# A change to a kernel

A Trainium2 kernel in raw Bass. Each change is traced through the code before it is run; then its result is given, and at the end why.

## The inputs

From the reference program:

~~~python
D_MODEL = 1024
BATCH = 1
SEQ = 256
DEPTH = 1
SSD_EXPAND = 2
SSD_D_INNER = SSD_EXPAND * D_MODEL
SSD_HEAD_DIM = 64
SSD_HEADS = SSD_D_INNER // SSD_HEAD_DIM
SSD_GROUPS = 4
SSD_HEADS_PER_GROUP = SSD_HEADS // SSD_GROUPS
SSD_STATE = 128
SSD_CONV = 4
SSD_CHUNK = 128
SSD_CONV_CH = SSD_D_INNER + 2 * SSD_GROUPS * SSD_STATE
SSD_DT_MIN = 0.001
SSD_DT_MAX = 0.1
DA_HEAD_DIM = 64
DA_HEADS = D_MODEL // (2 * DA_HEAD_DIM)
DA_V_DIM = 2 * DA_HEAD_DIM
DA_WIDTH = DA_HEADS * 2 * DA_HEAD_DIM
Q_BLOCK = 128
N_BRANCH = 2
D_FF = 2816
EPS = 1e-6
IN_SIZES = [SSD_D_INNER, SSD_CONV_CH, SSD_HEADS, DA_WIDTH, DA_WIDTH, DA_WIDTH, N_BRANCH * D_MODEL]
D_IN_PROJ = sum(IN_SIZES)
IN_SPLITS = np.cumsum(IN_SIZES)[:-1].tolist()
ROPE_THETA = 10000.0
BLOCK = 128
HEAD_DIM = 64
SWA_HEADS = 8
SWA_KV_HEADS = 2
SWA_GROUP = SWA_HEADS // SWA_KV_HEADS
WINDOW = 128
MLA_HEADS = 8
MLA_NOPE_DIM = 64
MLA_ROPE_DIM = 32
MLA_V_DIM = 64
MLA_QK_DIM = MLA_NOPE_DIM + MLA_ROPE_DIM
def setup_inputs(seed=0):
    out = dict(first_inputs(seed))
    for name, value in second_inputs(seed + 1).items():
        if name != "x":
            out[name + "_2"] = value
    return out
def setup_inputs(seed=0):
    import zlib
    import numpy as np
    out = dict(_drawn_inputs(seed))
    spreads = {}
    factors = {'gate_b': 8.0,
     'ssd_conv_b': 3.617,
     'ffn2_post_g': 3.24,
     'mix_norm_g_2': 8.0,
     'swa_sinks_2': 61.656,
     'q_norm_g_2': 8.0,
     'kv_norm_g_2': 8.0,
     'ffn_norm_g_2': 5.275,
     'final_norm_g_2': 8.237}
    for name, (base, spread) in spreads.items():
        noise = np.random.default_rng([zlib.crc32(name.encode()), seed]).standard_normal(out[name].shape)
        drawn = base * np.exp(spread * noise) if base else spread * noise
        out[name] = __import__('jax').numpy.asarray(drawn.astype(out[name].dtype))
    for name, factor in factors.items():
        out[name] = (out[name] * factor).astype(out[name].dtype)
    return out
~~~

## The kernel

This version passes the check below. Parts that the changes do not touch are left out, as marked.

~~~python
import math
from contextlib import ExitStack
import numpy as np
import concourse.bass as bass
from concourse import mybir
ALU = mybir.AluOpType
ACT = mybir.ActivationFunctionType
AX = mybir.AxisListType
F32 = mybir.dt.float32
F32R = mybir.dt.float32r
BF16 = mybir.dt.bfloat16
P = 128
D = 1024
# ... lines 14 to 20 left out
SSD_INNER, SSD_GROUPS, SSD_HEADS, SSD_P, SSD_N = 2048, 4, 32, 64, 128
HPG = SSD_HEADS // SSD_GROUPS
GW = HPG * SSD_P
# ... lines 24 to 136 left out
class Steps:
    def __init__(self, eng, sem):
        self.eng, self.sem, self.n = eng, sem, 0
    def inc(self, ins):
        self.n += 1
        ins.then_inc(self.sem, 1)
        return self.n
    def wait(self):
        self.eng.wait_ge(self.sem, self.n)
    def link(self, ins):
        self.inc(ins)
        self.wait()
def program(nc, w, out):
    with ExitStack() as ctx:
# ... lines 151 to 163 left out
        SCAN = nc.alloc_sbuf_tensor_at("SCAN", [P, 2048], F32, offset=nc.sbuf_base - 2 * 4 * 1024)
        BUF1 = sb("BUF1", [P, NT, 2048])
        BUF2 = sb("BUF2", [P, NT, 2048])
        QK = sb("QK", [P, 8, 2, TOK])
        V = sb("V", [P, NT, D])
        GAIN = sb("GAIN", [P, 2048])
        SCR = sb("SCR", [P, 3072])
# ... lines 171 to 176 left out
        SS = sb("SS", [P, 16])
        RS = sb("RS", [P, 16])
        DT = sb("DT", [P, 6, 64])
        EX = sb("EX", [P, 2, NT, SSD_HEADS])
        SM = sb("SM", [P, 40])
        ACC = ctx.enter_context(nc.psum_tensor("ACC", [P, 4, 512], F32))
        PS = [ACC[:, i, :] for i in range(4)]
# ... lines 184 to 188 left out
        IDENT, UPTO, AFTER = tab("ident"), tab("upto"), tab("after")
# ... lines 190 to 193 left out
        DECAY = [SCR[:, 1024 * n:1024 * (n + 1)].rearrange("p (h l) -> p h l", h=HPG) for n in (1, 0)]
        CUM = DT[:, 4, :]
        XDT, XDEC, STATE, Y = (SCAN[:, 512 * n:512 * n + 512] for n in range(4))
        T1, B0 = SCR[:, 2048:2560], SCR[:, 2560:3072]
# ... lines 198 to 216 left out
        PT2 = [REST[:, 768:1152], GAIN[:, 1536:1920]]
# ... lines 218 to 223 left out
        SQT = GAIN[:, 0:1024].rearrange("p (j t) -> p j t", j=4)
        SKT = GAIN[:, 1024:1536].rearrange("p (j t) -> p j t", j=2)
# ... lines 226 to 236 left out
        gain_loaded, gpre_loaded, tile_half = map(sem, ("gain_loaded", "pre_gain_loaded", "first_tile_of_pair"))
        chunk_half = sem("chunk_half")
        act_steps, dve_steps, pool_steps = sem("act_steps"), sem("dve_steps"), sem("pool_steps")
        rstd_ok, xn_ok, xn_turned, xt_hi, xt_lo = map(sem, ("rstd_ok", "xn_ok", "xn_turned", "xt_hi", "xt_lo"))
# ... lines 241 to 245 left out
        gate_ok, h_ready, hT_hi, hT_lo = map(sem, ("gate_ok", "hidden_ready", "hidden_hi", "hidden_lo"))
        rs_turned, rsb_ok = sem("row_factors_turned"), sem("row_factors_spread")
        low_kept, gate_sum, gate_scaled, gate_silu, up_sum, hidden_ok = map(
            sem, ("low_parts_kept", "gate_sums", "gate_scaled", "gate_silu", "up_sums", "hidden_products"))
        y_sq, y_rs, h_done = map(sem, ("y_squares", "y_rstd", "h_done"))
        out_ok, out_act, out_gained = sem("out_ok"), sem("out_scaled_by_act"), sem("out_gained")
        end_half, last_half = sem("last_unit_first_columns"), sem("last_rows_halves")
        conv_1, conv_done, conv_silu, x_turned, x_kept = map(
            sem, ("conv_first_tap", "conv_done", "conv_silu", "x_turned", "x_kept"))
        dt_raw, z_kept, qkv_kept = map(sem, ("dt_raw", "z_kept", "qkv_kept"))
        dt_low, dt_sum, dt_turned, beside_lo = map(sem, ("dt_low_kept", "dt_sum", "dt_turned", "beside_unit_half"))
        cum_kept, cum_stored, cum_spread = sem("cum_rows_kept"), sem("cum_rows_stored"), [
            sem(f"cum_rows_spread{n}") for n in range(2)]
        dt_abs, dt_exp, a_ok, cums, cums_exp, cum_cols = map(
# ... lines 260 to 265 stand in the diff
        lam_dot, lam_exp, lam_ok = map(sem, ("lam_dot", "lam_exp", "lam_ok"))
        scores, s_ready, p_exp, attn_ok, p_turned, p_kept, pv, o_kept, o_sq, o_rs, o_ok = map(
            sem, ("scores", "scores_masked", "probs", "attn_ok", "probs_turned", "probs_kept", "pv", "o_kept",
                  "o_squares", "o_rstd", "o_ok"))
        g_logit, gates_ok, merged, acc_read = map(sem, ("gate_logits", "gates_ok", "merged", "acc_read"))
        proj_kept, lat_rs, lat_ok, lat_turned, lat_hi, lat_lo, q_kept, kv_kept = map(
            sem, ("proj_kept", "lat_rstd", "lat_ok", "lat_turned", "lat_hi", "lat_lo", "q_kept", "kv_kept"))
        swa_roped, kdup_ok, swa_turned, swa_kept, mla_roped, kcat_ok, g2_kept, mla_turned, mla_kept = map(
            sem, ("swa_roped", "kdup_ok", "swa_turned", "swa_kept", "mla_roped", "kcat_ok", "gate2_kept",
                  "mla_turned", "mla_kept"))
        sc2, s2_ready, p2_exp, p2_normed, p2_turned, p2_kept, pv2, o2_hi, o2_lo, den_ok = map(
# ... lines 277 to 283 left out
        def score_bank(q):
            return 7 if q < SWA_HEADS and q % 2 else 4
        def g2_bank(n, t):
            return (2, 0, 2, 0)[n] + t
        def x_turned_at(t, k):
            if t == 0 and k < 4:
                return PS[(6, 7, 2, 3)[k]][:, 0:P]
            return PS[{(0, 1): 0, (1, 0): 1, (1, 1): 6}[t, k // 4]][:, k % 4 * P:(k % 4 + 1) * P]
# ... lines 292 to 298 stand in the diff
            return (2 if n == 1 else 4) + t
# ... lines 300 to 306 stand in the diff
        @block.sync
        def _(sp):
            def load(c, src, wide, at=0, total=None):
                s = slot(c)
                rows = src.shape[0] // P
                total = total or wide
                if c >= RING:
                    sp.wait_ge(w_used, c - RING + 1)
# ... lines 315 to 393 left out
        def _(act):
            own = Steps(act, act_steps)
            splits = iter(range(U_END))
            def split_hi():
# ... lines 398 to 402 left out
                nc.scalar.activation(WH[:, s, 0:n], RAW[:, s, 0:n], ACT.Copy).then_inc(w_hi, 1)
            def rsqrt(dst, src, n, signal, eps_scale=1.0 / D):
                own.wait()
                own.link(nc.scalar.activation(dst, src, ACT.Ln, scale=eps_scale, bias=EPS))
                nc.scalar.activation(dst, dst, ACT.Exp, scale=-0.5).then_inc(signal, 1)
                act.wait_ge(signal, n)
            def ln_exp():
                nc.scalar.preload_act_table_set("natural_log_exp_and_others")
            def h_rstd(n, t):
# ... lines 412 to 420 left out
                nc.scalar.activation(RS[:, t:t + 1], RS[:, t:t + 1], ACT.Exp, scale=-0.5).then_inc(rstd_ok, 1)
            def xn_hi(n, t):
                for q in range(2):
                    act.wait_ge(xn_turned, 4 * n + 2 * t + q + 1)
                    nc.scalar.activation(XTH[:, 4 * q:4 * q + 4, t * P:(t + 1) * P],
                                         PS[6 + q][:].rearrange("p (k c) -> p k c", k=4), ACT.Copy).then_inc(xt_hi, 1)
            def chunk_tile(a, b, t):
                act.wait_ge(w_used, b + 1) if t else act.wait_ge(chunk_half, CHUNK[a] + 1)
            def ffn(f, u0):
                n0 = FF_STEPS * f
                def low_parts(j, n):
# ... lines 432 to 435 left out
                    nc.scalar.activation(LOW[n], TOP[:, bank:bank + 2, TOK:2 * TOK], ACT.Copy).then_inc(low_kept, 1)
# ... lines 437 to 439 left out
                def hidden_hi(j):
                    act.wait_ge(hidden_ok, (FF_STEPS - 1) * f + j)
                    if j == FF_STEPS - 1:
                        nc.scalar.activation(LASTH, US.rearrange("p (k c) -> p k c", k=4), ACT.Copy).then_inc(hT_hi, 1)
                    else:
                        nc.scalar.activation(KTH[:, half_of(j)], US, ACT.Copy).then_inc(hT_hi, 1)
                c = u0 + FF_AT["a", 0]
                for t in range(NT):
                    chunk_tile(c, c + 1, t)
                    act.wait_ge(rstd_ok, 4 * f + t + 1)
                    nc.scalar.activation(SG[:, t, :], PS[4 + t][:, 0:256], ACT.Silu,
                                         scale=RS[:, t:t + 1]).then_inc(gate_ok, 1)
                split_hi()
                act.wait_ge(h_turned, f + 1)
                nc.scalar.activation(KTH[:, half_of(0)], PS[3], ACT.Copy).then_inc(hT_hi, 1)
# ... lines 455 to 468 left out
            def y_rstd(m, unit, t, half):
                act.wait_ge(w_used, unit + 1) if t else act.wait_ge(tile_half, HALF[unit - 1])
                own.wait()
                nc.scalar.activation(XN[:, t, :], ACC[:, 2 * t:2 * t + 2, :].rearrange("p b c -> p (b c)"),
                                     ACT.Square, accum_out=SS[:, 8 + t:9 + t]).then_inc(y_sq, 1)
# ... lines 474 to 509 left out
            def kt_hi(n, prev_unit, scale=1.0):
                act.wait_ge(k_turned, n + 1)
                act.wait_ge(w_used, prev_unit)
                nc.scalar.activation(KTH[:, half_of(n)], PS[7][:], ACT.Copy, scale=scale).then_inc(k_hi, 1)
# ... lines 514 to 546 left out
            def second_unit_hi():
                next(splits)
                for h in range(2):
                    act.wait_ge(second_loaded[h], 32)
                    a = slice(h * 1024, (h + 1) * 1024)
                    nc.scalar.activation(WH[:, 1, a], RAW[:, 1, a], ACT.Copy).then_inc(w_hi if h else second_hi, 1)
            act.dma_start(IDENT, w["tables"][:, 0:P]).then_inc(ident_loaded, 16)
# ... lines 554 to 573 left out
            def z_silu(n, a, b):
                for t in range(NT):
                    chunk_tile(a, b, t)
                    nc.scalar.activation(BUF2[:, t, n * 512:(n + 1) * 512], PS[z_bank(n, t)][:], ACT.Silu).then_inc(z_kept, 1)
            for m, (kind, n, h) in enumerate(XZ):
                c = U_XZ + m
                if kind == "x":
                    if n == 6:
                        act.wait_ge(cums, 1)
                        nc.scalar.activation(CUMT[:], PS[3][0:2 * SSD_HEADS, P:2 * P], ACT.Copy).then_inc(cum_kept, 1)
# ... lines 584 to 595 left out
                    act.wait_ge(conv_done, n + 1)
# ... lines 597 to 609 left out
                else:
                    split_hi()
                    act.wait_ge(w_used, c + 1)
                    nc.scalar.activation(DT_LOW, PS[7][0:SSD_HEADS, TOK:2 * TOK], ACT.Copy).then_inc(dt_low, 1)
                    own.inc(nc.scalar.activation(DT[:, 5, 0:32], ROWS[:, ROW["a_log"]:ROW["a_log"] + 32], ACT.Exp))
# ... lines 615 to 623 left out
            nc.scalar.activation(EX[:].rearrange("p a t h -> p (a t h)"), PS[3][:, 0:128], ACT.Exp).then_inc(cums_exp, 1)
            def qkv(u):
                n = u - U_QKV
                split_hi()
                if n == 13:
                    for t in range(NT):
                        chunk_tile(U_GATE0, U_GATE0 + 1, t)
                        nc.scalar.activation(BUF1[:, t, 0:512], PS[gate_bank(0, t)][:], ACT.Copy).then_inc(gate0_kept, 1)
                elif n == 12:
                    pass
                elif n < 8:
                    act.wait_ge(w_used, u + 1)
                    nc.scalar.activation(QK[:, 2 * (n % 4):2 * (n % 4) + 2, n // 4, :],
                                         PS[q_bank(n)][:].rearrange("p (f t) -> p f t", f=2),
                                         ACT.Copy).then_inc(qkv_kept, 1)
                elif n % 2:
                    for t in range(NT):
# ... lines 641 to 646 stand in the diff
                if r < 8:
                    g, c = divmod(r, 2)
                    act.wait_ge(cum_spread[r % 2], 16 * (r // 2 + 1))
                    E = DECAY[r % 2]
                    for e in range(HPG):
                        ins = nc.scalar.activation(E[:, e, :], E[:, e, :], ACT.Relu, scale=-1.0,
                                                   bias=CUM[:, c * 32 + g * HPG + e:c * 32 + g * HPG + e + 1])
                    own.link(ins)
# ... lines 655 to 670 stand in the diff
                if h:
                    act.wait_ge(p_turned, h)
                    nc.scalar.activation(PT, PS[6][:, 0:384], ACT.Copy).then_inc(p_kept, 1)
                if h < 8:
                    if h:
                        split_hi()
                    if h < 7:
                        kt_hi(h + 1, U_SSDW + h)
                    act.wait_ge(s_ready, h + 1)
                    for m in range(2):
                        for i, ks in enumerate((slice(0, P), slice(P, 3 * P))):
                            n = 2 * i + m
                            ins = nc.scalar.activation(SMAP[:, m, ks], SMAP[:, m, ks], ACT.Exp, scale=0.125,
                                                       bias=SM[:, 4 + n:5 + n], accum_out=SM[:, 8 + n:9 + n])
                            if i == 0:
                                own.inc(ins)
                        ins.then_inc(p_exp, 1)
                if h:
                    act.wait_ge(o_kept, h)
                    for i in range(NT):
                        own.wait()
                        own.inc(nc.scalar.activation(SQJ[:, i * P:(i + 1) * P], XN[:, i, (h - 1) * P:h * P], ACT.Square,
                                                     accum_out=SS[:, i * 8 + h - 1:i * 8 + h]))
            split_hi()
            rsqrt(RS[:], SS[:], 1, o_rs, 1.0 / P)
# ... lines 696 to 713 left out
            def latent_squares(c0, rank, ss):
                for t in range(NT):
                    own.inc(nc.scalar.activation(V[:, t, 0:rank], PROJ[:, t, c0:c0 + rank], ACT.Square,
                                                 scale=rank ** -0.5, accum_out=SS[:, ss + t:ss + t + 1]))
            def heads_hi(p):
# ... lines 719 to 723 left out
                nc.scalar.activation(KTH[:, (p % 4) * TOK:(p % 4 + 1) * TOK], PS[6][:, 0:TOK], ACT.Copy).then_inc(o2_hi, 1)
            def latent_hi(name, banks, last):
                for j, (bank, k) in enumerate(banks):
                    ins = nc.scalar.activation(KTH[:, j * TOK:(j + 1) * TOK], PS[bank][:, k * TOK:(k + 1) * TOK], ACT.Copy,
# ... lines 728 to 730 left out
            def uq_keep(n):
                act.wait_ge(w_used, U_UQ + n + 1)
                for t in range(NT):
                    nc.scalar.activation(QM[:, t, 4 * n:4 * n + 4, :].rearrange("p h c -> p (h c)"),
                                         PS[2 - 2 * n + t][:, 0:384], ACT.Copy).then_inc(q_kept, 1)
            def swa_keep(r):
                act.wait_ge(swa_turned, r + 1)
                dst = GAIN[:, r * 512:(r + 1) * 512]
                nc.scalar.activation(dst, PS[(6, 7, 6)[r]][:], ACT.Copy).then_inc(swa_kept, 1)
# ... lines 740 to 744 left out
            def kv_keep(t):
                act.wait_ge(w_used, U_UKV + 1) if t else act.wait_ge(kv_half, 1)
                for h in range(2):
                    nc.scalar.activation(V[:, t, h * 512:(h + 1) * 512], PS[2 * t + h][:], ACT.Copy).then_inc(kv_kept, 1)
            for q in range(6):
                if q % 2:
                    for t in range(NT):
                        chunk_tile(U_IN2 + q - 1, U_IN2 + q, t)
                        nc.scalar.activation(PROJ[:, t, q // 2 * 512:q // 2 * 512 + IN2_W[q // 2]],
                                             PS[in2_bank(q // 2, t)][:, 0:IN2_W[q // 2]], ACT.Copy).then_inc(proj_kept, 1)
# ... lines 755 to 791 left out
            def mla_keep(r):
                act.wait_ge(mla_turned, r + 1)
                nc.scalar.activation(QK[0:MLA_QK, r, :, :], PS[7][0:MLA_QK, :].rearrange("p (a t) -> p a t", a=2),
                                     ACT.Copy).then_inc(mla_kept, 1)
            for q in range(18):
# ... lines 797 to 822 left out
                if 1 <= q <= 16:
# ... lines 824 to 826 left out
                    nc.scalar.activation(PT2[(q - 1) % 2], PS[5][:, 0:384], ACT.Copy).then_inc(p2_kept, 1)
# ... lines 828 to 841 left out
            nc.scalar.activation(RS[:, 1:2], RS[:, 1:2], ACT.Exp, scale=-0.5).then_inc(rstd_ok, 1)
            act.wait_ge(rstd_ok, NT * 6)
            act.wait_ge(out_gained, 1)
            nc.scalar.activation(XN[:, 1, 0:512], XN[:, 1, 0:512], ACT.Copy, scale=RS[:, 1:2]).then_inc(out_act, 1)
        @block.gpsimd
        def _(pool):
            def gain(name, n=1):
                pool.dma_start(GAIN[:, 0:n * D], w[name].partition_broadcast(P)).then_inc(gain_loaded, 16)
# ... lines 850 to 856 left out
            pool.dma_start(XDT[:, 0:256], w["lam"].partition_broadcast(P)).then_inc(lam_loaded, 16)
# ... lines 858 to 861 left out
            def spread_cum(r):
# ... lines 863 to 866 left out
                elif r:
                    pool.wait_ge(ssd_y, r - 1)
# ... lines 869 to 871 left out
            for r in range(8):
# ... lines 873 to 877 left out
                if r:
                    pool.wait_ge(ys_ok, r)
                skip = ROWS[:, ROW["skip"] + g * HPG:ROW["skip"] + (g + 1) * HPG]
                nc.gpsimd.tensor_tensor(Y.rearrange("p (h c) -> p h c", h=HPG),
                                        BUF1[:, c, g * GW:(g + 1) * GW].rearrange("p (h c) -> p h c", h=HPG),
                                        skip.unsqueeze(2).to_broadcast([P, HPG, SSD_P]), ALU.mult).then_inc(skip_ok, 1)
            pool.wait_ge(ys_ok, 8)
# ... lines 885 to 912 left out
        def _(dve):
            own = Steps(dve, dve_steps)
            tt, ts, stt = nc.vector.tensor_tensor, nc.vector.tensor_scalar, nc.vector.scalar_tensor_tensor
# ... lines 916 to 951 left out
            def ffn(f, u0):
# ... lines 953 to 955 left out
                def sums(j, n, dst):
                    dve.wait_ge(low_kept, 2 * ((FF_STEPS - 1) * f + j - 1) + n + 1)
                    bank = 2 - 2 * n
                    tt(by_block(dst), TOP[:, bank:bank + 2, 0:TOK], LOW[n], ALU.add).then_inc((gate_sum, up_sum)[n], 1)
# ... lines 960 to 1005 left out
            def residual(m, t):
                dve.wait_ge(y_rs, NT * post_no[m] + t + 1)
                own.wait()
                stt(H[:, t, :], TB, RS[:, 8 + t:9 + t], H[:, t, :],
                    ALU.mult, ALU.add).then_inc(h_done, 1)
# ... lines 1011 to 1023 left out
            def add_h(m, unit, t):
                dve.wait_ge(tile_half, HALF[unit - 1]) if t == 0 else dve.wait_ge(w_used, unit + 1)
                for h in range(2):
                    s = H[:, t, h * 512:(h + 1) * 512]
                    ins = tt(s, PS[2 * t + h][:], s, ALU.add)
                    ins.then_inc(h_done, 1) if h else own.inc(ins)
# ... lines 1030 to 1125 left out
            def step_sizes(c):
                dve.wait_ge(dt_low, 1)
                tt(DT_SUM, PS[7][0:SSD_HEADS, 0:TOK], DT_LOW, ALU.add).then_inc(dt_sum, 1)
                dve.wait_ge(dt_turned, 1)
                bias = ROWS[:, ROW["dt_bias"]:ROW["dt_bias"] + 32].unsqueeze(1).to_broadcast([P, NT, 32])
                tt(DT[:, 0, :].rearrange("p (t h) -> p t h", t=NT),
                   PS[7][:, 0:NT * SSD_HEADS].rearrange("p (t h) -> p t h", t=NT), bias, ALU.add).then_inc(dt_raw, 1)
                dve.wait_ge(dt_raw, 1)
                stt(DT[:, 1, :], DT[:, 0, :], -1.0, DT[:, 0, :], ALU.mult, ALU.min).then_inc(dt_abs, 1)
                own.link(ts(DT[:, 0, :], DT[:, 0, :], 0.0, None, ALU.max))
                dve.wait_ge(lam_loaded, 16)
                lam = XDT[:, 0:256].rearrange("p (a b c) -> p a b c", a=2, b=2)
                T1L = T1[:, 0:128].rearrange("p (a c) -> p a c", a=2)
                own.link(tt(T1L, lam[:, :, 0, :], lam[:, :, 1, :], ALU.mult))
                nc.vector.tensor_reduce(SM[:, 36:38], T1L, AX.X, ALU.add).then_inc(lam_dot, 1)
                split_lo()
            def decay_rates():
                dve.wait_ge(dt_exp, 1)
                e, y, z, q = DT[:, 1, :], DT[:, 2, :], DT[:, 3, :], DT[:, 4, :]
                own.link(ts(y, e, 2.0, None, ALU.add))
                own.link(nc.vector.reciprocal(y, y))
                own.link(tt(y, y, e, ALU.mult))
                own.link(tt(z, y, y, ALU.mult))
                own.link(ts(q, z, 1.0 / 15, None, ALU.mult))
                for d in (13, 11, 9, 7, 5, 3):
                    own.link(stt(q, q, 1.0 / d, z, ALU.add, ALU.mult))
                own.link(stt(q, q, 1.0, y, ALU.add, ALU.mult))
                own.link(stt(DT[:, 2, :], q, 2.0, DT[:, 0, :], ALU.mult, ALU.add))
                stt(DT[:, 3, :].rearrange("p (t h) -> p t h", t=NT), DT[:, 2, :].rearrange("p (t h) -> p t h", t=NT), -1.0,
                    DT[:, 5, 0:32].unsqueeze(1).to_broadcast([P, NT, 32]), ALU.mult, ALU.mult).then_inc(a_ok, 1)
                dve.wait_ge(lam_exp, 1)
                own.link(tt(SM[:, 38:39], SM[:, 37:38], SM[:, 36:37], ALU.subtract))
                ts(SM[:, 39:40], SM[:, 38:39], -LAM_INIT, None, ALU.add).then_inc(lam_ok, 1)
                dve.wait_ge(lam_ok, 1)
                own.link(ts(ROWS[:, ROW["dt_bias"]:ROW["dt_bias"] + 8], ROWS[:, ROW["sinks"]:ROW["sinks"] + 8], -1.0, None, ALU.mult))
            for m, (kind, n, h) in enumerate(XZ):
# ... lines 1162 to 1165 left out
                if kind == "x":
                    dve.wait_ge(conv_1, n + 1)
                    for back in (1, 2, 3):
                        for f in range(2):
                            j = GC["conv_w"] + (CONV_K - 1 - back) * XBC_TILES + 2 * n + f
                            dst = CONV[:, f * TOK + back:(f + 1) * TOK]
                            ins = stt(dst, PS[n % 2][:, f * TOK:(f + 1) * TOK - back], COLS[:, j:j + 1], dst,
                                      ALU.mult, ALU.add)
                            if back == 3 and f == 1:
                                ins.then_inc(conv_done, 1)
                            else:
                                own.inc(ins)
# ... lines 1178 to 1184 left out
            dve.wait_ge(x_turned, 9)
            nc.vector.tensor_copy(B0, PS[6][:]).then_inc(x_kept, 1)
            dve.wait_ge(cums, 1)
            nc.vector.tensor_copy(CUM, PS[3][:, 0:64]).then_inc(cum_cols, 1)
            dve.wait_ge(cums_exp, 1)
            dve.wait_ge(gain_loaded, 32)
            def by_head(ap):
# ... lines 1192 to 1197 stand in the diff
                    g, c = divmod(r, 2)
                    xs = BUF1[:, c, g * GW:(g + 1) * GW]
                    hs = slice(c * 32 + g * HPG, c * 32 + (g + 1) * HPG)
                    if r:
                        dve.wait_ge(ssd_y, r)
                    own.link(tt(by_head(XDT), by_head(xs), heads_bc(DT[:, 2, hs]), ALU.mult))
# ... lines 1204 to 1222 stand in the diff
                    dve.wait_ge(ssd_cbm, r + 1)
# ... lines 1224 to 1239 stand in the diff
                nc.vector.tensor_copy(XN[:, :, h * P:(h + 1) * P],
                                      PS[6][:, 0:256].rearrange("p (i c) -> p i c", i=NT)).then_inc(o_kept, 1)
            dve.wait_ge(ys_ok, 8)
            for h in range(9):
                if h < 8:
                    dve.wait_ge(scores, h + 1)
                    if h:
                        own.wait()
                    f = -8.0 * slopes[h]
                    for m in range(2):
                        own.inc(stt(SMAP[:, m, :], tab("dist"), f, PS[4 + m][:, 0:384], ALU.mult, ALU.add))
                    own.wait()
                    own.inc(nc.vector.tensor_reduce(SM[:, 0:2], SMAP[:, :, 0:P], AX.X, ALU.max))
                    own.link(nc.vector.tensor_reduce(SM[:, 2:4], SMAP[:, :, P:3 * P], AX.X, ALU.max))
# ... lines 1254 to 1258 left out
                if h < 8:
                    dve.wait_ge(p_exp, 2 * (h + 1))
                    own.link(nc.vector.reciprocal(SM[:, 12:16], SM[:, 8:12]))
                    own.link(ts(SM[:, 16:20], SM[:, 12:16], SM[:, 39:40], None, ALU.mult))
                    if h:
                        dve.wait_ge(p_turned, h)
                    own.inc(ts(ATT[:, 0:P], SMAP[:, 0, 0:P], SM[:, 12:13], None, ALU.mult))
                    own.link(ts(ATT[:, P:3 * P], SMAP[:, 0, P:3 * P], SM[:, 14:15], None, ALU.mult))
                    own.inc(stt(ATT[:, 0:P], SMAP[:, 1, 0:P], SM[:, 17:18], ATT[:, 0:P], ALU.mult, ALU.add))
                    stt(ATT[:, P:3 * P], SMAP[:, 1, P:3 * P], SM[:, 19:20], ATT[:, P:3 * P], ALU.mult,
                        ALU.add).then_inc(attn_ok, 1)
# ... lines 1270 to 1274 left out
            for p in range(2):
                for t in range(NT):
                    o4 = XN[:, t, p * 512:(p + 1) * 512].rearrange("p (h c) -> p h c", c=P)
                    tt(o4, o4, RS[:, t * 8 + 4 * p:t * 8 + 4 * p + 4].unsqueeze(2).to_broadcast([P, 4, P]),
# ... lines 1279 to 1282 left out
            def first_merge(gates, b, signal):
                t, cols = b // 2, slice((b % 2) * 512, (b % 2 + 1) * 512)
                tt(V[:, t, cols], PS[b][:], gates[:, t, cols], ALU.mult).then_inc(signal, 1)
            def second_merge(m, gates, unit):
                def product(b):
                    g = slice(D + (b % 2) * 512, D + (b % 2) * 512 + 512)
                    if m:
                        own.inc(stt(MB[:, b, :], gates[:, b // 2, g], 1.0, PS[b][:], ALU.add, ALU.mult))
                    else:
                        own.inc(tt(MB[:, b, :], PS[b][:], gates[:, b // 2, g], ALU.mult))
                def add(b):
                    v = (BUF2 if m else V)[:, b // 2, (b % 2) * 512:(b % 2 + 1) * 512]
                    tt(v, v, MB[:, b, :], ALU.add).then_inc(merged, 1)
# ... lines 1296 to 1298 left out
                for b in range(2):
                    product(b)
                    own.wait()
                    add(b)
# ... lines 1303 to 1312 left out
            for n in range(4):
# ... lines 1314 to 1318 left out
                for t in range(NT):
                    if n:
                        chunk_tile(gate_unit(n), gate_unit(n) + 1, t)
                    tt(BUF1[:, t, cols], PS[gate_bank(n, t)][:] if n else BUF1[:, t, cols], GAIN[:, cols],
                       ALU.add).then_inc(g_logit, 1)
# ... lines 1324 to 1338 left out
            def rope(x, cos, sin, heads, half, signal):
# ... lines 1340 to 1351 left out
                tt(x2, x2, t[2], ALU.add).then_inc(signal, 1)
            def latent_scale(c0, rank, ss, n):
                dve.wait_ge(lat_rs, n)
                for t in range(NT):
                    a = PROJ[:, t, c0:c0 + rank]
                    ins = ts(a, a, RS[:, ss + t:ss + t + 1], None, ALU.mult)
                    own.inc(ins) if t == 0 else ins.then_inc(lat_ok, 1)
# ... lines 1359 to 1386 left out
            def key_cat():
                dve.wait_ge(kv_kept, 4)
                nc.vector.tensor_copy(KM[:, :, :, 0:NOPE],
                                      V[:].rearrange("p t (h c) -> p t h c", h=MLA_HEADS)[:, :, :, 0:NOPE]).then_inc(kcat_ok, 1)
            def branch_merge(t):
                dve.wait_ge(g2_kept, 4)
                dve.wait_ge(w_used, U_OSWA + 2) if t else dve.wait_ge(tile_half, HALF[U_OSWA])
                for h in range(2):
                    a = BUF2[:, t, h * 512:(h + 1) * 512]
                    stt(a, a, 1.0, PS[2 * t + h][:], ALU.add, ALU.mult).then_inc(acc_read, 1)
# ... lines 1397 to 1451 left out
            stt(XN[:, 0, :], H[:, 0, :], RS[:, 0:1], GAIN[:, 0:D], ALU.mult, ALU.mult).then_inc(out_ok, 1)
            for h in range(2):
                dve.wait_ge(w_used, U_END) if h else dve.wait_ge(end_half, 1)
                a = slice(h * 512, (h + 1) * 512)
                tt(H[:, 1, a], PS[2 + h][:], H[:, 1, a], ALU.add).then_inc(last_half, 1)
                dve.wait_ge(last_half, h + 1)
                tt(XN[:, 1, a], H[:, 1, a], GAIN[:, a], ALU.mult).then_inc(out_gained, 1)
            dve.wait_ge(rstd_ok, NT * 6)
            dve.wait_ge(out_gained, 2)
            ts(XN[:, 1, 512:1024], XN[:, 1, 512:1024], RS[:, 1:2], None, ALU.mult).then_inc(out_ok, 1)
        @block.tensor
        def _(pe):
            mm = nc.tensor.matmul
# ... lines 1465 to 1525 left out
            def first_half(c, banks, free=None):
                pe.wait_ge(w_lo, c + 1)
                for t in range(NT):
                    if free:
                        free(t)
                    ins = half(c, 0, t, banks[t])
                ins.then_inc(w_used, 1)
            def second_half(c, banks):
                pe.wait_ge(w_lo, c + 1)
                half(c, 1, 0, banks[0]).then_inc(chunk_half, 1)
                half(c, 1, 1, banks[1]).then_inc(w_used, 1)
# ... lines 1537 to 1722 left out
            def idle_products(n):
                for _ in range(n):
                    mm(PS[5][:, 0:TOK], XN[:, 0, 0:P], XN[:, 0, 0:TOK], start=True, stop=True)
# ... lines 1726 to 1733 left out
            def turn_x(n):
# ... lines 1735 to 1737 left out
                for f in range(2):
                    for t in range(NT):
                        ins = nc.tensor.transpose(PS[6 + n % 2][:, f * TOK + t * P:f * TOK + (t + 1) * P],
                                                  XSIL[:, f * TOK + t * P:f * TOK + (t + 1) * P], IDENT)
                ins.then_inc(x_turned, 1)
            for m, (kind, n, h) in enumerate(XZ):
                c = U_XZ + m
                if kind == "x":
                    if n > 1:
                        pe.wait_ge(conv_done, n - 1)
# ... lines 1748 to 1754 left out
                elif n and h:
                    second_half(c, (z_bank(n, 0), z_bank(n, 1)))
                elif n == 1:
                    half(c, 0, 1, z_bank(1, 1)).then_inc(w_used, 1)
                elif n:
                    first_half(c, (4, 5), lambda t: pe.wait_ge(z_kept, 1 + t if n == 2 else 5 + t))
                if (kind, n, h) == ("x", 5, 0):
                    pe.wait_ge(a_ok, 1)
                    pe.wait_ge(z_kept, 4)
                    for k, tri in enumerate((UPTO, AFTER)):
                        for v in range(NT):
                            mm(PS[3][:, k * 64 + v * 32:k * 64 + (v + 1) * 32], tri, DT[:, 3, v * 32:(v + 1) * 32],
                               start=True, stop=True)
                    mm(PS[3][0:2 * SSD_HEADS, P:2 * P], DT[:, 3, :], UPTO, start=True, stop=True).then_inc(cums, 1)
                if (kind, n, h) == ("x", 11, 0):
                    pe.wait_ge(conv_silu, 10)
                    pe.wait_ge(x_kept, 7)
                    for g in range(SSD_GROUPS):
                        ins = nc.tensor.transpose(PS[6][:, g * P:(g + 1) * P], BT[:, g, 0:P], IDENT)
                    ins.then_inc(x_turned, 1)
            def qkv(u):
                n = u - U_QKV
                if n < 8:
                    if n == 0:
                        pe.wait_ge(conv_done, 11)
                    elif n == 1:
                        pe.wait_ge(z_kept, 8)
                    else:
                        pe.wait_ge(qkv_kept, n - 1)
# ... lines 1784 to 1792 stand in the diff
            u = U_QKV + 1
            for r in range(9):
                if r < 8:
                    g, c = divmod(r, 2)
                    if r:
                        pe.wait_ge(ssd_cbm, r)
                    mm(PS[2][:, 0:P], BT[:, g, c * P:(c + 1) * P], CT[:, g, c * P:(c + 1) * P], start=True,
                       stop=True).then_inc(ssd_cb, 1)
                if r:
# ... lines 1802 to 1830 stand in the diff
                if h == 8:
                    pe.wait_ge(s_ready, 8)
                    pe.wait_ge(w_lo, gate_unit(1) + 1)
                    half(gate_unit(1), 0, 0, gate_bank(1, 0))
                if h:
                    pe.wait_ge(attn_ok, h)
                    if h >= 2:
                        pe.wait_ge(o_kept, h - 1)
                    for b in range(3):
                        ins = nc.tensor.transpose(PS[6][:, b * P:(b + 1) * P], ATT[:, b * P:(b + 1) * P], IDENT)
                    ins.then_inc(p_turned, 1)
                if h < 8:
                    if h:
                        pe.wait_ge(s_ready, h)
                    for m in range(2):
                        ms = slice(m * 64, (m + 1) * 64)
                        mm(PS[4 + m][:, 0:P], QK[ms, h, 0, 0:P], QK[ms, h, 1, 0:P], start=True, stop=True)
                        ins = mm(PS[4 + m][:, P:3 * P], QK[ms, h, 0, P:TOK], QK[ms, h, 1, :], start=True, stop=True)
# ... lines 1849 to 1851 left out
                if h:
                    pe.wait_ge(p_kept, h)
                    vs = slice((h - 1) * P, h * P)
                    mm(PS[6][:, 0:P], PT[:, 0:P], V[:, 0, vs], start=True, stop=True)
                    mm(PS[6][:, P:2 * P], PT[:, P:2 * P], V[:, 0, vs], start=True, stop=False)
                    mm(PS[6][:, P:2 * P], PT[:, 2 * P:3 * P], V[:, 1, vs], start=False, stop=True).then_inc(pv, 1)
                if h < 8:
                    if h < 7:
                        if h % 2:
                            pe.wait_ge(ys_ok, h + 3)
                        turn_rows(h + 1, BUF2, 2 * (h + 1))
                    pe.wait_ge(k_lo, h + 1)
                    if h == 0:
                        pe.wait_ge(y_gated, 8)
                        pe.wait_ge(gate0_kept, 2)
                    rows(U_SSDW + h, h == 0, h == 7, half=h % 2)
            for n in range(1, 4):
# ... lines 1869 to 1878 left out
                if n > 1:
                    first_half(gate_unit(n), (gate_bank(n, 0), gate_bank(n, 1)), attention_rows if n == 3 else None)
                second_half(gate_unit(n) + 1, (gate_bank(n, 0), gate_bank(n, 1)))
            pe.wait_ge(acc_read, 4)
            def first_merged():
                pe.wait_ge(merged, 1)
                turn_tile(12, V, 0, 0)
            by_pairs(8, U_DAW, XN, ready=lambda s: pe.wait_ge(o_ok, s + 1), turned=True, then=first_merged)
            by_pairs(12, U_WOUT, V, ready=lambda s: pe.wait_ge(merged, (1, 3, 2, 4)[s]), turned=True)
# ... lines 1888 to 1891 left out
            def turn_latent(bank, c0, tiles):
                for k in range(tiles):
                    for t in range(NT):
                        ins = nc.tensor.transpose(PS[bank][:, k * TOK + t * P:k * TOK + (t + 1) * P],
                                                  PROJ[:, t, c0 + k * P:c0 + (k + 1) * P], IDENT)
# ... lines 1897 to 1949 left out
            def pair_scores(q):
# ... lines 1951 to 1956 left out
                for ps, qt, kt in heads:
                    mm(ps[:, P:3 * P], qt[:, P:TOK], kt[:, :], start=True, stop=True).then_inc(sc2, 1)
            def head_scores(q):
# ... lines 1960 to 1964 left out
                mm(PS[4][:, P:3 * P], qt[:, P:TOK], kt[:, :], start=True, stop=True).then_inc(sc2, 1)
# ... lines 1966 to 1998 left out
            first_half(U_IN2 + 4, (4, 5), lambda t: pe.wait_ge(proj_kept, t + 1))
# ... lines 2000 to 2089 left out
            by_pairs(16, U_OUT2, BUF2, ready=lambda s: pe.wait_ge(merged, 4 + (1, 3, 2, 4)[s]), turned=True,
# ... lines 2091 to 2121 left out
~~~

## The check

Each version is built for the chip and then run in the instruction-level simulator with its race detector on. The run must end, and the outputs must be finite and agree with the reference within bounds. A version can fail by a data race, a semaphore race, a deadlock, NaN or inf, wrong values, a read of memory that it has not written, or a refusal by the build. The simulator fills memory that was never written with NaN and refuses most reads of bytes that still belong to an earlier tile.

## Change 1, to the kernel above

~~~diff
--- before.py
+++ after.py
@@ -260,6 +260,7 @@
             sem, ("dt_abs", "dt_exp", "a_ok", "cums", "cums_exp", "cum_columns"))
         ssd_cb, ssd_cbm, ssd_e, ssd_m, xdec_ok, ssd_y, ssd_st = map(
             sem, ("ssd_cb", "ssd_cb_masked", "ssd_decay", "ssd_mix", "ssd_xdec", "ssd_y", "ssd_state"))
+        yt_kept, y_turned, off_ok = map(sem, ("y_turned_kept", "y_turned_back", "off_diagonal_scaled"))
         state_ok, skip_ok, y_read, y_gated, y_rms, ys_ok = map(
             sem, ("state_ok", "skip_ok", "y_read", "y_gated", "y_rms", "ys_ok"))
         k_turned, k_hi, k_lo = map(sem, ("k_turned", "k_hi", "k_lo"))
@@ -292,7 +293,7 @@
         def gate_unit(n):
             return U_GATE + 2 * n - 2 if n else U_GATE0
         def gate_bank(n, t):
-            return ((4, 0), (4, 5), (6, 7), (4, 5))[n][t]
+            return ((0, 1), (4, 5), (6, 7), (4, 5))[n][t]
         def in2_bank(n, t):
             return ((4, 5), (0, 1), (4, 5))[n][t]
         def z_bank(n, t):
@@ -300,7 +301,9 @@
         def q_bank(n):
             return 5 - n % 2 if n else 0
         def v_bank(n, t):
-            return ((0, 1), (7, 5))[n][t]
+            return ((0, 1), (4, 5))[n][t]
+        def heads_turned(n):
+            return V[:, 0, 0:512] if n < 4 else GAIN[:, 0:512]
         def slot(c):
             return c % RING
         block = ctx.enter_context(nc.Block())
@@ -641,6 +644,10 @@
                         chunk_tile(u - 1, u, t)
                         nc.scalar.activation(V[:, t, (n - 9) * 256:(n - 7) * 256], PS[v_bank(n // 2 - 4, t)][:],
                                              ACT.Copy).then_inc(qkv_kept, 1)
+            def squares(n):
+                act.wait_ge(y_gated, n + 1)
+                own.inc(nc.scalar.activation(PS[3][:], Y, ACT.Square, accum_out=SS[:, 4:5]))
+                rsqrt(RS[:, 4:5], SS[:, 4:5], n + 1, y_rms, 1.0 / GW)
             qkv(U_QKV)
             u = U_QKV + 1
             for r in range(9):
@@ -655,16 +662,17 @@
                     nc.scalar.activation(E, E, ACT.Exp, scale=-1.0).then_inc(ssd_e, 1)
                 if r:
                     n = r - 1
+                    act.wait_ge(ssd_y, r)
+                    nc.scalar.activation(heads_turned(n), PS[7][:], ACT.Copy).then_inc(yt_kept, 1)
                     if n % 2 == 0:
                         act.wait_ge(ssd_st, n + 1)
                         nc.scalar.activation(STATE, PS[6][:], ACT.Copy).then_inc(state_ok, 1)
-                    act.wait_ge(y_gated, n + 1)
-                    act.wait_ge(ssd_m, min(r + 1, 8)) if r < 8 else None
-                    own.inc(nc.scalar.activation(T1, Y, ACT.Square, accum_out=SS[:, 4:5]))
-                    rsqrt(RS[:, 4:5], SS[:, 4:5], n + 1, y_rms, 1.0 / GW)
+                if r >= 2:
+                    squares(r - 2)
                 for _u in range(beside(r)):
                     if u == U_GATE0 + 1:
                         kt_hi(0, 0)
+                        squares(7)
                     qkv(u)
                     u += 1
             for h in range(9):
@@ -1192,6 +1200,18 @@
                 return ap.rearrange("p (h c) -> p h c", h=HPG)
             def heads_bc(ap):
                 return ap.unsqueeze(2).to_broadcast([P, HPG, SSD_P])
+            def gated(n):
+                g, c = divmod(n, 2)
+                dve.wait_ge(skip_ok, n + 1)
+                dve.wait_ge(y_turned, n + 1)
+                own.link(tt(Y, PS[3][:], Y, ALU.add))
+                if c:
+                    own.link(tt(Y, Y, T1, ALU.add))
+                tt(Y, Y, BUF2[:, c, g * GW:(g + 1) * GW], ALU.mult).then_inc(y_gated, 1)
+            def normed(n):
+                g, c = divmod(n, 2)
+                dve.wait_ge(y_rms, n + 1)
+                stt(BUF2[:, c, g * GW:(g + 1) * GW], Y, RS[:, 4:5], GAIN[:, g * GW:(g + 1) * GW], ALU.mult, ALU.mult).then_inc(ys_ok, 1)
             split_lo()
             for r in range(9):
                 if r < 8:
@@ -1204,19 +1224,13 @@
                     if c == 0:
                         tt(by_head(XDEC), by_head(XDT), heads_bc(EX[:, 1, c, g * HPG:(g + 1) * HPG]),
                            ALU.mult).then_inc(xdec_ok, 1)
-                if r:
-                    n = r - 1
-                    g, c = divmod(n, 2)
-                    dve.wait_ge(skip_ok, r)
-                    dve.wait_ge(ssd_y, r)
-                    own.link(tt(Y, PS[3][:], Y, ALU.add))
-                    if c:
-                        dve.wait_ge(ssd_st, r)
-                        own.link(tt(by_head(T1), by_head(PS[6][:]),
-                                    heads_bc(EX[:, 0, c, g * HPG:(g + 1) * HPG]), ALU.mult))
-                        own.link(tt(Y, Y, T1, ALU.add))
-                    zs = BUF2[:, c, g * GW:(g + 1) * GW]
-                    tt(Y, Y, zs, ALU.mult).then_inc(y_gated, 1)
+                if r >= 2:
+                    gated(r - 2)
+                if r and r % 2 == 0:
+                    g, c = divmod(r - 1, 2)
+                    dve.wait_ge(ssd_st, r)
+                    tt(by_head(T1), by_head(PS[6][:]), heads_bc(EX[:, 0, c, g * HPG:(g + 1) * HPG]),
+                       ALU.mult).then_inc(off_ok, 1)
                 if r < 8:
                     dve.wait_ge(ssd_cb, r + 1)
                     tt(CBM[:], PS[2][:, 0:P], UPTO, ALU.mult).then_inc(ssd_cbm, 1)
@@ -1224,16 +1238,15 @@
                     dve.wait_ge(ssd_e, r + 1)
                     E = DECAY[r % 2]
                     tt(E, E, CBM[:].unsqueeze(1).to_broadcast([P, HPG, P]), ALU.mult).then_inc(ssd_m, 1)
-                if r:
-                    dve.wait_ge(y_rms, r)
-                    stt(zs, Y, RS[:, 4:5], GAIN[:, g0(n) * GW:(g0(n) + 1) * GW], ALU.mult, ALU.mult).then_inc(ys_ok, 1)
-                else:
-                    def g0(n):
-                        return n // 2
+                if r >= 2:
+                    normed(r - 2)
                 for _u in range(beside(r)):
                     if r == 8 and _u:
                         kt_lo(0)
                     split_lo()
+            dve.wait_ge(off_ok, 4)
+            gated(7)
+            normed(7)
             slopes = [2.0 ** (-8.0 * (h + 1) / DA_HEADS) for h in range(DA_HEADS)]
             def o_keep(h):
                 dve.wait_ge(pv, h + 1)
@@ -1784,9 +1797,16 @@
                     channels(u, q_bank(n))
                 elif n % 2 == 0:
                     v = n // 2 - 4
-                    first_half(u, (v_bank(v, 0), v_bank(v, 1)), lambda t: pe.wait_ge(qkv_kept, 7) if v else pe.wait_ge(conv_done, 12))
+                    first_half(u, (v_bank(v, 0), v_bank(v, 1)), lambda t: pe.wait_ge(qkv_kept, 7 + v) if v else pe.wait_ge(conv_done, 12))
                 else:
                     second_half(u, (v_bank(n // 2 - 4, 0), v_bank(n // 2 - 4, 1)))
+            def turn_back(n):
+                pe.wait_ge(yt_kept, n + 1)
+                if n:
+                    pe.wait_ge(y_rms, n)
+                for b in range(4):
+                    ins = nc.tensor.transpose(PS[3][:, b * P:(b + 1) * P], heads_turned(n)[:, b * P:(b + 1) * P], IDENT)
+                ins.then_inc(y_turned, 1)
             qkv(U_QKV)
             pe.wait_ge(conv_silu, 12)
             pe.wait_ge(z_kept, 8)
@@ -1802,29 +1822,32 @@
                     n = r - 1
                     g, c = divmod(n, 2)
                     if n:
-                        pe.wait_ge(y_gated, n)
+                        turn_back(n - 1)
                     pe.wait_ge(cums_exp, 1)
                     pe.wait_ge(cum_cols, 1)
                     if c == 0:
                         pe.wait_ge(xdec_ok, n // 2 + 1)
+                        if n:
+                            pe.wait_ge(off_ok, n // 2)
                         mm(PS[6][:], B0[:, g * P:(g + 1) * P], XDEC, start=True, stop=True).then_inc(ssd_st, 1)
                     else:
                         pe.wait_ge(state_ok, n // 2 + 1)
                         mm(PS[6][:], CT[:, g, P:TOK], STATE, start=True, stop=True).then_inc(ssd_st, 1)
                     pe.wait_ge(ssd_m, r)
                     for e in range(HPG):
-                        ins = mm(PS[3][:, e * SSD_P:(e + 1) * SSD_P], DECAY[n % 2][:, e, :], XDT[:, e * SSD_P:(e + 1) * SSD_P],
-                                 start=True, stop=True)
+                        ins = mm(PS[7][(e % 2) * SSD_P:(e % 2 + 1) * SSD_P, (e // 2) * P:(e // 2 + 1) * P],
+                                 XDT[:, e * SSD_P:(e + 1) * SSD_P], DECAY[n % 2][:, e, :], start=True, stop=True)
                     ins.then_inc(ssd_y, 1)
                 for _u in range(beside(r)):
                     if u < U_GATE0:
                         qkv(u)
                     elif u == U_GATE0:
-                        first_half(u, (4, 0), lambda t: pe.wait_ge(qkv_kept, 8 + t))
+                        first_half(u, (0, 1), lambda t: pe.wait_ge(qkv_kept, 9 + t))
                         pe.wait_ge(qkv_kept, 12)
+                        turn_back(7)
                         turn_rows(0, BUF2, 0)
                     else:
-                        second_half(u, (4, 0))
+                        second_half(u, (0, 1))
                     u += 1
             pe.wait_ge(gate0_kept, 1)
             for h in range(9):
~~~

### Trace

1. The diff, hunk by hunk.
   - New semaphores `yt_kept`, `y_turned`, `off_ok`.
   - `gate_bank(0)` moves from banks (4,0) to (0,1). The second `v_bank` moves from (7,5) to (4,5). `heads_turned(n)` names `V[:,0,0:512]` for n<4, else `GAIN[:,0:512]`.
   - ACT: `squares(n)` now writes `PS[3]`, runs one trip later (`squares(r-2)`), and the last runs at `U_GATE0 + 1`. ACT also copies `PS[7]` out.
   - DVE: `gated`/`normed` run one trip later, `T1` is formed early with `off_ok`, and trip 7 runs after the loop.
   - PE: `turn_back`, products into `PS[7]` with operands swapped, waits 7+v and 9+t, and the gate unit in banks 0,1.

2. Is the swapped product the same value? Formerly `DECAY` was stationary, giving [l,c]. Now `XDT` (64 columns) is stationary and `DECAY` moving, giving [c,l] at partitions `(e % 2) * SSD_P` and columns `(e // 2) * P`. Block b holds head 2b in partitions 0-63 and 2b+1 in 64-127. Its transpose gives columns 128b..128b+127 in head order, the old layout. The largest index is e=7: partitions 64:128, columns 384:512, inside one bank. The Trainium skill's TensorE page allows an output starting at partition 64 as a column tile. Each product is a single start/stop, and by the PSUM page a start clears bits, not data, so neighbouring heads survive.

3. `PS[7]` reuse. At r=1 PE waits `ssd_m` 1, which DVE raises after its `x_turned`/`B0` section; the lines copying the last odd x tile are left out. At r=2, `turn_back(0)` waits `yt_kept` 1 before the second set. At r=8, `turn_back(6)` waits `yt_kept` 7. In the U_GATE0 unit, `turn_back(7)` waits `yt_kept` 8 before `turn_rows(0, BUF2, 0)`, whose tile `kt_hi` reads from `PS[7]`. Ordered throughout.

4. `PS[3]`: PE transposes, DVE reads, ACT squares. `turn_back(n)` waits `y_rms` n, which follows `squares(n-1)`. `squares(n)` waits `y_gated` n+1, which follows DVE's read. The first transpose, at r=2, comes after the waits on `cums_exp` and `cum_cols` at r=1. After trip 7, `rows` at h=0 waits `y_gated` 8 and `gate0_kept` 2. ACT issues `squares(7)`, whose completion `rsqrt` waits for, before `qkv(u)` that raises `gate0_kept`. That closes the last write to the bank.

5. Does `heads_turned` destroy anything? `V[:,0,0:512]` is next written by the keep of n=9. `beside` is left out; 13 units follow the first, and the n<4 choice needs unit 9 after `turn_back(3)`, at PE trip 5. The schedule cannot be read here. For n≥4, `GAIN[:,0:512]` is the gain of g=0, last read by `normed(1)` at DVE r=3. ACT's write at r=5 needs `ssd_y` 5, hence `ssd_m` 5, hence `gated(2)`, hence `skip_ok` 3, for which Pool waited `ys_ok` 2. Overwriting is safe. A later copy waits `ssd_y` r, raised after the previous `turn_back` on PE in order.

6. `T1` and `PS[6]`. At r=2 `T1` comes from `PS[6]` after `ssd_st` 2, and `off_ok` becomes 1. PE at r=3 waits `off_ok` 1 before overwriting `PS[6]`; at r=7 it waits 3. `gated(1)` reads `T1` at r=3, after that trip's `own.link` on `XDT`, a later DVE instruction already complete. At trip 8 no such link follows, and `dve.wait_ge(off_ok, 4)` stands before `gated(7)`. Both cases hold.

7. `Y`, `RS`, `SS`. Pool's skip for n waits `ys_ok` n, raised by `normed(n-1)`. `gated(n)` waits `skip_ok` n+1. `squares(n)` overwrites `RS[:,4:5]` after `y_gated` n+1, so after `normed(n-1)`. One buffer suffices.

8. The moved banks. `qkv_kept` is 8 after q units 0..7, so `7 + v` = 8 frees banks 4 and 5 for n=10. Unit 9 brings 10, so `9 + t` frees 0 and 1 for the gate. Unit 11 brings 12, awaited before the attention scores take 4 and 5. Counts agree.

9. Steady cycle at r=4. PE: `turn_back(2)` needs `yt_kept` 3 and `y_rms` 2, both from ACT trip 3. DVE: `gated(2)` needs `y_turned` 3 (PE trip 4) and `skip_ok` 3. ACT: `squares(2)` needs `y_gated` 3. No cycle there. Pool now sees `ys_ok` r only after DVE trip r+1, which needs `ssd_e` r+2 and thus the spread of trip r+1. Pool must issue that spread before waiting. `DECAY` and `cum_spread` are double, and `spread_cum(r)` in its `elif r:` branch waits `ssd_y` r-1, which fits issue one ahead. The calls themselves are left out.

10. The tail is tighter. ACT at `U_GATE0 + 1`: `kt_hi(0, 0)`, `squares(7)`, then `qkv(u)` with its `split_hi()`. DVE at r=8: `split_lo()`, `kt_lo(0)`, `split_lo()`, then `gated(7)`. `kt_lo(0)` is met, since `kt_hi` stands before `squares(7)`. Does the second `split_lo()` need that very `split_hi()`? If so, ACT waits for `y_gated` 8 and DVE for the weight's high part: a deadlock.

11. How far ahead is ACT? At h==8 PE waits `w_lo` for `gate_unit(1)` before raising `p_turned` 8, while ACT waits `p_turned` 8 before the split after its loop. With only h=1..7 splitting inside, and if the gate units follow the eight `U_SSDW` units, ACT must leave the scan already two units ahead. DVE's place relative to ACT depends on the body and calls of `split_lo`, which are left out. One unit behind closes the question; level with ACT means a hang. The printed lines do not settle it.

12. Turned rows: `turn_rows(0, BUF2, 0)` needs the g=0 rows normed. `turn_back(7)` waited `y_rms` 7, so `gated(6)`, `skip_ok` 7 and `ys_ok` 6 came first. Satisfied.

13. Weighing. Every printed bank, buffer and count closes. The riskiest new access is ACT's square into `PS[3]`, closed by `pe.wait_ge(y_rms, n)` and at the end by `gate0_kept` 2. The remaining danger is the tail order of `squares(7)`, `split_hi` and the last `split_lo`, a possible deadlock resting on unseen lines. The forecast is a pass, with deadlock as the main alternative.

Verdict before the run: it passes the check (chance of passing: 58 in 100).

### Result

The version deadlocked.

~~~text
DeadlockException: Deadlock detected!
simulate(): machine quiescent with 34 timeline(s) still parked — deadlock:
  core 0 I-1079: parked on SemWait { wait: SyncWait { sync_type: semaphore, id: 201, ant_name: Some("y_gated"), wait_mode: sem_ge_imm, wait_value: Some(8), wait_reg: None }, receive_overhead_ns: 8 }
  core 0 I-2068: parked on SemWait { wait: SyncWait { sync_type: semaphore, id: 203, ant_name: Some("ys_ok"), wait_mode: sem_ge_imm, wait_value: Some(8), wait_reg: None }, receive_overhead_ns: 8 }
  core 0 I-207: parked on SemWait { wait: SyncWait { sync_type: semaphore, id: 107, ant_name: Some("weights_used"), wait_mode: sem_ge_imm, wait_value: Some(69), wait_reg: None }, receive_overhead_ns: 0 }
  core 0 I-2809: parked on SemWait { wait: SyncWait { sync_type: semaphore, id: 105, ant_name: Some("weights_hi"), wait_mode: sem_ge_imm, wait_value: Some(71), wait_reg: None }, receive_overhead_ns: 7 }
  core 0 I-6726: parked on SemWait { wait: SyncWait { sync_type: semaphore, id: 143, ant_name: Some("gate0_kept"), wait_mode: sem_ge_imm, wait_value: Some(1), wait_reg: None }, receive_overhead_ns: 29 }
[cut]
~~~

## Trying a fix

Step 10 found this cycle. ACT's `squares(7)` is parked on `y_gated` 8, ahead of the `split_hi()` that likely raises `weights_hi` to 71; DVE's last `split_lo()` awaits 71 ahead of `gated(7)`. The repair must run trip 7 before that split. The message is cut.

~~~diff
--- before.py
+++ after.py
@@ -1244,8 +1244,8 @@
                     if r == 8 and _u:
                         kt_lo(0)
+                        dve.wait_ge(off_ok, 4)
+                        gated(7)
+                        normed(7)
                     split_lo()
-            dve.wait_ge(off_ok, 4)
-            gated(7)
-            normed(7)
             slopes = [2.0 ** (-8.0 * (h + 1) / DA_HEADS) for h in range(DA_HEADS)]
             def o_keep(h):
~~~

After `kt_lo(0)`, `gated(7)` needs `skip_ok` 8, which follows `normed(6)`, and `y_turned` 8 from the U_GATE0 unit. `squares(7)` then answers `normed(7)` before ACT reaches its split. `gate0_kept` still follows the square into `PS[3]`. The moved lines run once only if `beside(8)` is 2, as the single `kt_lo(0)` suggests. A race on `V`, resting on the left-out `beside`, could still show, so a pass is likely but not sure. Chance of passing: 82 in 100.

The patched version passed the check.

The run confirms the cycle and the patch, in the simulator and not on a chip. It cures the fault: the eighth `y_gated` no longer waits for the last split. The try's "must run trip 7 before that split" was too strict: by the code, `gated(7)` alone ahead of the split breaks this cycle, because ACT's `split_hi()` waits for `squares(7)` and not for `normed(7)`. Moving `squares(7)` behind `qkv(u)` would break it too, but `gate0_kept` would then no longer follow the square into `PS[3]`, and PE would need a further wait, such as `y_rms` 8, before `rows` if `rows`, whose body is left out, writes that bank. Moving `squares(7)` behind `qkv(u)` is untested. The single run of the moved lines rested on the left-out `beside`.

## Why change 1 failed

The rule comes from the code: on in-order instruction streams, a wait must not stand before the work that its own signaller needs. Before the change, trip 7's gating, square and norm all stood ahead of the `beside(r)` units at `r == 8`, on DVE and ACT alike, so neither engine's split came between them.

A chip would hang too: the Trainium skill's page on debugging hangs lists an unsatisfiable set of semaphore waits as a cause.

The trace in hindsight. Step 10 wrote down the exact cycle, and step 11 let it go: "One unit behind closes the question; level with ACT means a hang." Step 13 then forecast a pass, which holds only if DVE's last split needs just an earlier high part; no printed line supports that.

Printed code pointed to the level case. ACT calls `qkv(U_QKV)`, with one `split_hi()`, before its scan loop, and DVE calls `split_lo()` before its own. Inside, each makes one call per `beside(r)` unit. `kt_hi(0, 0)` and `kt_lo(0)` belong to the same last call. Matched that way, the final `split_lo()` needs the `split_hi()` inside `qkv(U_GATE0 + 1)`, which the change left behind `squares(7)`. The body of `split_lo` and some of the calls before the scan are left out, so before the run this pairing was an inference. The deadlock and the pass of the patched version bear this out.

The order in step 4 holds. The wait on `gate0_kept` 1 in the message follows from the same cycle, since ACT raises that semaphore only behind `squares(7)`.

To carry over. When software pipelining moves a stage's last trip past a loop, list what each engine issues between its new wait and its next signal. Pair calls such as `split_hi` and `split_lo` one by one at the tail, to see whether either engine's signal stands behind the other's wait.
